# A change to a kernel

A Trainium2 kernel in raw Bass for eight cores. Each change is traced through the code before it is run; then its result is given, and at the end why.

## The inputs

From the reference program:

~~~python
D_MODEL = 1024
BATCH = 8
SEQ = 2048
DEPTH = 2
HEAD_DIM = 64
CONV_CH = D_MODEL // 4
LRU_WIDTH = D_MODEL // 4
LRU_HEADS = LRU_WIDTH // HEAD_DIM
ATT_WIDTH = D_MODEL // 2
ATT_HEADS = ATT_WIDTH // HEAD_DIM
D_MIX = CONV_CH + LRU_WIDTH + ATT_WIDTH
D_IN_PROJ = 2 * CONV_CH + 2 * LRU_WIDTH + 3 * ATT_WIDTH
IN_SPLITS = (CONV_CH, 2 * CONV_CH, 2 * CONV_CH + LRU_WIDTH, 2 * CONV_CH + 2 * LRU_WIDTH,
             2 * CONV_CH + 2 * LRU_WIDTH + ATT_WIDTH, 2 * CONV_CH + 2 * LRU_WIDTH + 2 * ATT_WIDTH)
CONV_KERNEL = 31
LRU_CONV_KERNEL = 4
LRU_C = 8.0
DILATED_PATTERNS = ((128, 1), (512, 4), (2048, 16))
ROPE_THETA = 10000.0
N_MEM = 256
MEM_HEADS = 4
MEM_HEAD_DIM = D_MODEL // MEM_HEADS
D_FF = 2816
FFN_CONV_KERNEL = 3
EPS = 1e-6
def setup_inputs(seed: int = 0) -> dict:
    key = jax.random.key(seed)
    ks = iter(jax.random.split(key, 40))
    L = DEPTH
    f32 = jnp.float32
    def nrm(shape, fan_in):
        return jax.random.normal(next(ks), shape, f32) * (fan_in ** -0.5)
    def gain(shape):
        return 1.0 + 0.05 * jax.random.normal(next(ks), shape, f32)
    def bias(shape):
        return 0.02 * jax.random.normal(next(ks), shape, f32)
    x = jax.random.normal(next(ks), (BATCH, SEQ, D_MODEL), f32)
    mem = jax.random.normal(next(ks), (BATCH, N_MEM, D_MODEL), f32)
    u = jax.random.uniform(next(ks), (L, LRU_WIDTH), f32, 0.9, 0.999)
    a0 = u ** (1.0 / LRU_C)
    lru_lambda = jnp.log(a0) - jnp.log1p(-a0)
    blk = LRU_WIDTH // LRU_HEADS
    return {
        "x": x,
        "mem": mem,
        "g_mix_pre": gain((L, D_MODEL)),
        "w_in": nrm((L, D_MODEL, D_IN_PROJ), D_MODEL),
        "conv_w": nrm((L, CONV_KERNEL, CONV_CH), CONV_KERNEL),
        "conv_b": bias((L, CONV_CH)),
        "conv_ln_g": gain((L, CONV_CH)),
        "conv_ln_b": bias((L, CONV_CH)),
        "lru_conv_w": nrm((L, LRU_CONV_KERNEL, LRU_WIDTH), LRU_CONV_KERNEL),
        "lru_conv_b": bias((L, LRU_WIDTH)),
        "lru_w_a": nrm((L, LRU_HEADS, blk, blk), blk),
        "lru_b_a": bias((L, LRU_WIDTH)),
        "lru_w_i": nrm((L, LRU_HEADS, blk, blk), blk),
        "lru_b_i": bias((L, LRU_WIDTH)),
        "lru_lambda": lru_lambda,
        "w_out": nrm((L, D_MIX, D_MODEL), D_MIX),
        "g_mix_post": gain((L, D_MODEL)),
        "g_mem_pre": gain((L, D_MODEL)),
        "g_mem_kv": gain((L, D_MODEL)),
        "w_mem_q": nrm((L, D_MODEL, D_MODEL), D_MODEL),
        "w_mem_kv": nrm((L, D_MODEL, 2 * D_MODEL), D_MODEL),
        "w_mem_o": nrm((L, D_MODEL, D_MODEL), D_MODEL),
        "g_mem_post": gain((L, D_MODEL)),
        "g_ffn_pre": gain((L, D_MODEL)),
        "w_up": nrm((L, D_MODEL, 2 * D_FF), D_MODEL),
        "ffn_conv_w": nrm((L, FFN_CONV_KERNEL, 2 * D_FF), FFN_CONV_KERNEL),
        "ffn_conv_b": bias((L, 2 * D_FF)),
        "w_down": nrm((L, D_FF, D_MODEL), D_FF),
        "g_ffn_post": gain((L, D_MODEL)),
    }
~~~

## The kernel

This version passes the check below. Parts that the changes do not touch are left out, as marked.

~~~python
import contextlib
import numpy as np
import concourse.bass as bass
import concourse.mybir as mybir
from concourse.bass_utils import run_bass_kernel_spmd
F32 = mybir.dt.float32
BF16 = mybir.dt.bfloat16
AF = mybir.ActivationFunctionType
ALU = mybir.AluOpType
S = 2048
D = 1024
NL = 2
TB = 512
NTB = 4
NMEM = 256
DFF = 2816
NGC = 22
HT = 1024
# ... lines 19 to 28 left out
NPAR = -(-_o // 8) * 8
W_IN_EXT = 2560
# ... lines 31 to 38 stand in the diff
    return slice(h * HT, (h + 1) * HT)
class Book:
# ... lines 41 to 47 left out
    def hit(self, sem, *events, by=1):
        self.count[sem] += by
        for e in events:
            self.spot[e] = (sem, self.count[sem])
        return self.handles[sem], by
    def due(self, engine, *events):
        args = []
        for e in events:
            if self.past is None:
                continue
            sem, value = self.past.spot[e]
            if self.seen.get((engine, sem), 0) < value:
                self.seen[(engine, sem)] = value
                args.append((self.handles[sem], value))
        return args
    def open_tile(self, tile, banks=1, hold=False, at=None):
        b = self.next_bank if at is None else at
        while at is None and b % banks or any(b + i in self.held for i in range(banks)):
            b = (b + 1) % 8
        self.next_bank = (b + banks) % 8
        emptied = []
        for i in range(b, b + banks):
            if i in self.in_bank and ("emptied", self.in_bank[i]) not in emptied:
                emptied.append(("emptied", self.in_bank[i]))
            self.in_bank[i] = tile
            if hold:
                self.held[i] = tile
        self.bank_of[tile] = b
        return b, emptied
    def close_tile(self, tile):
        self.held = {b: t for b, t in self.held.items() if t != tile}
    def bank(self, tile):
        return self.bank_of[tile] if self.past is None else self.past.bank_of[tile]
# ... lines 81 to 86 left out
    def slot(self, ring, key):
        return (self if self.past is None else self.past).slot_of.get((ring, key), 0)
class Weave:
    def __init__(self):
        self.sides = []
    def add(self, side, delay=0, every=1):
        one = [side, delay, every]
        self.sides.append(one)
        return one
# ... lines 96 to 98 left out
    def tick(self):
        for one in list(self.sides):
            if one[1] > 0:
                one[1] -= 1
            else:
                one[1] = one[2] - 1
                self.step(one)
    def finish(self, *some):
        for one in (some or list(self.sides)):
            while one in self.sides:
                self.step(one)
class Weights:
    def __init__(self):
        self.order = []
        for l in range(NL):
# ... lines 114 to 122 stand in the diff
        self.asked = 0
    def slot(self, w):
        return self.index[w] % 4
def program(nc, bk, wts, dr, sb, psum):
    ps = [psum[:, b * TB:(b + 1) * TB] for b in range(8)]
    XH, HH, PAR, MSK, MEAN, IDENT, CST = (sb[n] for n in ("XH", "HH", "PAR", "MSK", "MEAN", "IDENT", "CST"))
    SQY, SQX, RS, WS = (sb[n] for n in ("SQY", "SQX", "RS", "WS"))
    WV, VS, GW, CSN, RT, QT, KT, VR, PP, P2, OS, R2, CA = (
# ... lines 131 to 137 stand in the diff
    def par(l, name, i=0):
        c = PC[name] + i
        return PAR[:, l, c:c + 1]
    def pair(b):
        return psum[:, b * TB:b * TB + HT]
    def yf(h, c):
        return YFH[h][:, c, :] if c < 4 else YFX[h][:, c - 4, :]
# ... lines 145 to 151 stand in the diff
        for c in range(8):
            for w in bk.due("pe", ("consts",), ("sq", nm, c), *(emptied if c == 0 else [])):
                pe.wait_ge(*w)
            for tq in range(2):
                mm = pe.matmul(ps[b + tq], MEAN, SQY[:, bk.slot("sqy", (nm, c)), tbs(tq)], start=c == 0, stop=c == 7)
            mm.then_inc(*bk.hit("full", ("sq_used", nm, c), *([("full", tile)] if c == 7 else [])))
            yield
        bk.close_tile(tile)
    def pe_stat_x(pe, nm):
        tile = ("norm", nm)
        b, emptied = bk.open_tile(tile, 2, hold=True)
        for c in range(8):
            for tq in range(2):
                for w in bk.due("pe", ("consts",), ("sq", nm, c, tq), *(emptied if c == 0 else [])):
                    pe.wait_ge(*w)
                pe.matmul(ps[b + tq], MEAN, SQX[:, bk.slot("sqx", (nm, c, tq)), :], start=c == 0, stop=c == 7).then_inc(
                    *bk.hit("full", ("sq_used", nm, c, tq), *([("full", tile)] if c == 7 and tq == 1 else [])))
            yield
        bk.close_tile(tile)
# ... lines 171 to 173 left out
        slot, prev = bk.take("rs", 2, nm)
# ... lines 175 to 185 left out
    def act_pre(act, nm):
        l, kind, h = nm
        for c in range(8):
            for tq in range(2):
                slot, prev = bk.take("sqx", 4, (nm, c, tq))
                if nm == FIRST and tq:
                    continue
                for w in bk.due("act", x_made(nm, c), *[("sq_used", *key) for key in prev]):
                    act.wait_ge(*w)
                act.activation(out=SQX[:, slot, :], in_=XH[h][:, c, tbs(tq)], func=AF.Square).then_inc(
                    *bk.hit("sq", ("sq", nm, c, tq)))
            yield
        act_root(act, nm)
        yield
    FIRST = (0, "mix_pre", 0)
    def dve_first(dve):
        for c in range(8):
# ... lines 203 to 205 left out
            dve.tensor_tensor(out=SQX[:, bk.slot("sqx", (FIRST, c, 1)), :], in0=x, in1=x, op=ALU.mult).then_inc(
                *bk.hit("sqv", ("sq", FIRST, c, 1)))
    def x_made(nm, c):
        l, kind, h = nm
        if kind == "mix_pre":
            return ("x_in", h, c // 2) if l == 0 else ("x", (l - 1, "ffn_post", h), c)
# ... lines 212 to 218 stand in the diff
            for w in bk.due("dve", ("rs", nm), x_made(nm, c), *h_free(nm)):
                dve.wait_ge(*w)
            dve.scalar_tensor_tensor(out=HH[h][:, c, :], in0=XH[h][:, c, :], scalar=par(l, "g_" + kind, c),
                                     in1=RS[:, bk.slot("rs", nm), :], op0=ALU.mult, op1=ALU.mult).then_inc(
                *bk.hit("h", ("h", l, kind, c, h), *([("rs_used", nm)] if c == 7 else [])))
            yield
    def dve_post(dve, nm, src):
        l, kind, h = nm
        def scale(c):
            for w in bk.due("dve", ("rs", nm), ("y", l, kind, h, c)):
                dve.wait_ge(*w)
            dve.scalar_tensor_tensor(out=src(h, c), in0=src(h, c), scalar=par(l, "g_" + kind, c), in1=RS[:, bk.slot("rs", nm), :],
                                     op0=ALU.mult, op1=ALU.mult).then_inc(
# ... lines 232 to 241 left out
    def run(side):
        for _ in side:
            pass
    def pe_proj(pe, tile, w, rhs, events, used=False):
        b, emptied = bk.open_tile(tile)
        s = wts.slot(w)
        for kc in range(8):
# ... lines 249 to 251 left out
        mm.then_inc(*bk.hit("full", ("full", tile), *([("w_used", w)] if used else [])))
    def pe_half(pe, tile, w, rhs, events):
        b, emptied = bk.open_tile(tile, 2)
        s = wts.slot(w)
        for tq in range(2):
            for kc in range(8):
                for x in bk.due("pe", *((("w", w), *emptied) if kc + tq == 0 else ()), *events(kc)):
                    pe.wait_ge(*x)
                mm = pe.matmul(ps[b + tq], WS[:, s, kc, :], rhs(kc, tq), start=kc == 0, stop=kc == 7)
        mm.then_inc(*bk.hit("full", ("full", tile), ("w_used", w)))
# ... lines 262 to 268 left out
    def pool_feed(pool, last):
        while wts.asked <= min(last, len(wts.order) - 1):
            n = wts.asked
            w = wts.order[n]
            for x in bk.due("pool", *([("w_used", wts.order[n - 4])] if n >= 4 else [])):
                pool.wait_ge(*x)
            pool.dma_start(out=WS[:, n % 4, :, :], in_=w_source(w)).then_inc(*bk.hit("ws%d" % (n % 4), ("w", w), by=16))
            wts.asked += 1
# ... lines 277 to 281 left out
        for oc in range(8):
# ... lines 283 to 287 left out
        slot, prev = bk.take("sqy", 2, (nm, oc))
# ... lines 289 to 293 left out
        act.copy(out=dst(h, oc), in_=pair(bk.bank(tile))).then_inc(*bk.hit("y", tile, ("emptied", tile)))
    def act_proj_out(act, weave, l, kind, h, free):
        for oc in range(8):
            act_y(act, l, kind, h, oc, yt, free(oc))
            weave.tick()
# ... lines 299 to 304 left out
        for i, (g, tq) in enumerate(GROUPS):
# ... lines 306 to 328 left out
        b, emptied = bk.open_tile(tile)
        for kc in range(8):
# ... lines 331 to 333 left out
        mm.then_inc(*bk.hit("full", ("full", tile)))
# ... lines 335 to 362 left out
        for tq in range(2):
# ... lines 364 to 368 left out
                *bk.hit("bx", ("bx", l, ch, tb), ("emptied", tile)))
        for tq in range(2):
# ... lines 371 to 375 left out
                *bk.hit("bg", ("bg", l, ch, tb), ("emptied", tile)))
# ... lines 377 to 386 left out
        for i, (g, tq) in enumerate(GROUPS):
# ... lines 388 to 424 left out
        tb = 2 * h + tq
        n, slot = rotation(h, g, tq, qk)
        for i, (ab, cs) in enumerate(((0, 0), (1, 1), (0, 1), (1, 0))):
# ... lines 428 to 457 left out
        for tq in range(2):
# ... lines 459 to 476 left out
        for i, (g, tq) in enumerate(GROUPS):
# ... lines 478 to 514 left out
        return sum(len(range(S)[queries]) for _, queries in unit_parts(u))
# ... lines 516 to 536 left out
        b, emptied = bk.open_tile(tile, 2, at=2 * (t % 2))
# ... lines 538 to 550 left out
        mm.then_inc(*bk.hit("full", ("full", tile)))
# ... lines 552 to 571 left out
        src, _ = p_tile(l, u)
# ... lines 573 to 580 left out
        mm.then_inc(*bk.hit("full", ("pv_done", l, u), *([("full", tile)] if t in LAST else []),
                            *([("v_used", l, p, pat)] if m == 3 and i == 1 else [])))
    def pe_beside(pe, l, t):
        for tb in range(NTB):
# ... lines 585 to 611 left out
            mm.then_inc(*bk.hit("full", ("full", tile)))
    def pe_ln(pe, l, tb, kind):
        tile = (kind, l, tb)
        b, emptied = bk.open_tile(tile, at=7)
# ... lines 616 to 619 left out
        mm.then_inc(*bk.hit("full", ("full", tile)))
# ... lines 621 to 624 left out
        a, tq = n // 2, n % 2
        tile = ("lru", l, it, n)
        b, emptied = bk.open_tile(tile, at=6)
        for w in bk.due("pe", *emptied, ("gw", l), ("ub", l, it)):
            pe.wait_ge(*w)
        pe.matmul(ps[6], GW[:, 2 * a + ch, :], UB[:, tbs(tq)], start=True, stop=True).then_inc(*bk.hit("full", ("full", tile)))
# ... lines 631 to 655 left out
        for tb in range(NTB):
# ... lines 657 to 704 left out
        a, tq = n // 2, n % 2
        tile = ("lru", l, it, n)
# ... lines 707 to 709 left out
            *bk.hit("gate", ("gate_e", l, it, a), ("emptied", tile)))
# ... lines 711 to 739 left out
                    pool.tensor_copy(out=UB, in_=U).then_inc(*bk.hit("ub", ("ub", l, tb)))
# ... lines 741 to 744 left out
                    pool.tensor_copy(out=SQ[:, ch, :], in_=AC[tb % 2][:, ch, :]).then_inc(*bk.hit("sqp", ("mean_in", l, ch, tb)))
# ... lines 746 to 748 left out
                    pool.tensor_tensor(out=T1, in0=T2, in1=T2, op=ALU.mult).then_inc(*bk.hit("a2", ("a2", l, tb)))
# ... lines 750 to 754 left out
                        pool.tensor_tensor(out=SQ[:, 2 + ch, :], in0=a, in1=a, op=ALU.mult).then_inc(*bk.hit("sqp", ("norm_in", l, ch, tb)))
# ... lines 756 to 779 left out
        for at, name in ((8, "lru_b_a"), (10, "lru_b_i"), (12, "conv_ln_g"), (14, "conv_ln_b")):
# ... lines 781 to 784 left out
        for tb in range(NTB):
# ... lines 786 to 811 left out
        for tb in range(NTB):
# ... lines 813 to 833 left out
            dve.tensor_tensor(out=T3, in0=T3, in1=U, op=ALU.mult).then_inc(*bk.hit("lru", ("iu", l, it)))
# ... lines 835 to 837 left out
            dve.tensor_tensor(out=T3, in0=T3, in1=T1, op=ALU.mult).then_inc(*bk.hit("lru", ("biu", l, it)))
# ... lines 839 to 846 left out
                dve.tensor_copy(out=CST[:, 16:17], in_=T1[:, HT - 1:HT]).then_inc(*bk.hit("lru", ("carry", l, it)))
            dve.tensor_tensor(out=BG[:, ch, hts(hf)], in0=T1, in1=BG[:, ch, hts(hf)], op=ALU.mult).then_inc(*bk.hit("lru", ("lru_out", l, it)))
# ... lines 849 to 864 left out
        tb, ch = n // 2, n % 2
        before = [("full", ("conv", l, ch_, tb_)) for tb_, ch_ in [((n - 3) // 2, (n - 3) % 2)] if n >= 3]
# ... lines 867 to 874 left out
    def sp_values(sp, l, n):
        p, pat = n // 3, (2, 0, 1)[n % 3]
        slot, prev = bk.take("vr", 5, (p, pat)) if l == 0 else (bk.slot("vr", (p, pat)), [((n - 5) // 3, (2, 0, 1)[(n - 5) % 3])] if n >= 5 else [])
        before = [("v_used", l, *key) for key in prev]
# ... lines 879 to 890 left out
            src = src.rearrange("(k r) c -> k r c", k=128)
# ... lines 892 to 900 stand in the diff
        for c in range(8):
            for w in bk.due("pe", ("sq", nm, c), *(emptied if c == 0 else [])):
                pe.wait_ge(*w)
            mm = pe.matmul(ps[b][:, 0:NMEM], MEAN, SQX[:, bk.slot("sqx", (nm, c)), 0:NMEM], start=c == 0, stop=c == 7)
            mm.then_inc(*bk.hit("full", ("sq_used", nm, c), *([("full", ("norm", nm))] if c == 7 else [])))
            if c % 2:
# ... lines 907 to 981 stand in the diff
        for c in range(8):
            slot, prev = bk.take("sqx", 4, (nm, c))
            for w in bk.due("act", ("memx", l), *[("sq_used", *key) for key in prev]):
                act.wait_ge(*w)
            act.activation(out=SQX[:, slot, 0:NMEM], in_=MT[:, c, :], func=AF.Square).then_inc(*bk.hit("sq", ("sq", nm, c)))
            if c % 2:
# ... lines 988 to 1040 stand in the diff
            for w in bk.due("dve", ("rs", nm), ("memx", l)):
# ... lines 1042 to 1057 stand in the diff
    def conv_buf(gc, which):
        return (UU if which else GT)[:, gc % 2, :]
    def pe_up(pe, weave, l, h):
        for gc, which in UP:
# ... lines 1062 to 1064 left out
    def pe_down(pe, weave, l, h):
        at = {}
        for n, (oc, part) in enumerate(DOWN):
# ... lines 1068 to 1071 left out
            for tq in range(2):
                for i in range(HG):
                    gc = HG * part + i
# ... lines 1075 to 1077 left out
            mm.then_inc(*bk.hit("full", ("wd_used", l, n), *([("full", tile)] if part else [])))
# ... lines 1079 to 1081 left out
        for gc, which in UP:
            cc = gc + NGC * which
            tile = ("up", l, h, gc, which)
# ... lines 1085 to 1108 left out
        for oc in range(8):
# ... lines 1110 to 1116 left out
        for gc, which in UP:
            cc = gc + NGC * which
            tile = ("up", l, h, gc, which)
# ... lines 1120 to 1124 left out
                                     in1=out[:, 1:HT], op0=ALU.mult, op1=ALU.add).then_inc(*bk.hit("tap", ("tap", tile)))
# ... lines 1126 to 1129 left out
                *bk.hit("tap", ("conv", tile), ("emptied", tile)))
            weave.tick()
    def dve_fix(dve, l):
# ... lines 1133 to 1138 left out
        dve.tensor_tensor(out=FIX[:, :, 0], in0=FIX[:, :, 0], in1=w0, op=ALU.mult).then_inc(*bk.hit("fix", ("fix_a", l)))
# ... lines 1140 to 1142 left out
        dve.tensor_tensor(out=FIX[:, :, 0], in0=FIX[:, :, 0], in1=FIX[:, :, 2], op=ALU.add).then_inc(*bk.hit("fix", ("fix_b", l)))
        for w in bk.due("dve", ("fix_b", l)):
            dve.wait_ge(*w)
        for t in range(2):
            ins = dve.tensor_tensor(out=FIX[:, :, t], in0=FIX[:, :, t], in1=bias, op=ALU.add)
        ins.then_inc(*bk.hit("fix", ("fix", l)))
# ... lines 1149 to 1155 stand in the diff
            pool.wait_ge(*w)
        pool.dma_start(out=WD[:, n % 3, :, :], in_=dr["w_dn"][l, oc, :, HG * part:HG * part + HG, :]).then_inc(
            *bk.hit("wd%d" % (n % 3), ("wd", l, n), by=16))
    def pool_product(pool, l, h, gc):
# ... lines 1160 to 1167 stand in the diff
    def pool_ffn(pool, l, h):
        nd = len(DOWN)
        for gc in range(NGC):
# ... lines 1171 to 1181 left out
    with nc.Block() as block:
        @block.tensor
        def _(pe):
            weave = Weave()
            for l in range(NL):
# ... lines 1187 to 1189 left out
                weave.add(pe_stat_y(pe, (l, "mix_post", 0)), 1)
                kv = weave.add(pe_kv_stat(pe, l), 4)
# ... lines 1192 to 1213 stand in the diff
                weave.add(pe_stat_y(pe, (l, "ffn_post", 0)), 1)
                pe_down(pe, weave, l, 0)
# ... lines 1216 to 1223 left out
        def _(act):
            weave = Weave()
            for l in range(NL):
                for h in range(2):
                    act_project(act, weave, l, h)
                act_mix(act, l)
                weave.add(act_kv_norm(act, l), 3)
# ... lines 1231 to 1251 stand in the diff
                act_up(act, weave, l, 0)
                weave.finish()
# ... lines 1254 to 1262 left out
        def _(dve):
# ... lines 1264 to 1268 left out
            dve.memset(MEAN, 1.0 / D).then_inc(*bk.hit("consts", ("consts",)))
            for l in range(NL):
                for h in range(2):
                    dve_project(dve, weave, l, h)
                dve_mix(dve, l)
# ... lines 1274 to 1285 stand in the diff
                dve_fix(dve, l)
                run(dve_pre(dve, (l, "ffn_pre", 1)))
# ... lines 1288 to 1292 left out
            run(dve_post(dve, (NL - 1, "ffn_post", 1), yf))
        @block.gpsimd
# ... lines 1295 to 1301 stand in the diff
        def _(sp):
            for l in range(NL):
                sp.dma_start(out=PAR[:, l, :], in_=dr["par"][l]).then_inc(*bk.hit("setup_sp", ("par",), by=16))
            for c in range(8):
                sp.dma_start(out=XH[0][:, c, :], in_=dr["xT"][c * 128:(c + 1) * 128, hts(0)]).then_inc(
# ... lines 1307 to 1319 left out
def sbuf_map(nc):
    base = -(-nc.sbuf_base // 64) * 64
    t = {}
    def put(name, shape, dtype, offset):
        n = int(np.prod(shape[1:])) * (4 if dtype == F32 else 2)
        t[name] = nc.alloc_sbuf_tensor_at(name, shape, dtype, offset=offset)[:]
        return offset + n
# ... lines 1327 to 1372 left out
    o = put("R2", [128, 2, TB], F32, o)
# ... lines 1374 to 1387 stand in the diff
    put("YFX1", [128, 4, HT], F32, o)
    o = put("GT", [128, 2, HT], F32, o)
# ... lines 1390 to 1393 left out
def build_once(past):
    nc = bass.Bass("TRN2", target_bir_lowering=False)
    dr = {}
    for name, shape in (("xT", [D, S]), ("memT", [D, NMEM]), ("par", [NL, 128, NPAR]), ("w_in", [NL, W_IN_EXT // 128, 128, 8, 128]),
# ... lines 1398 to 1401 left out
        dr[name] = nc.dram_tensor(name, shape, F32, kind="ExternalInput").ap()
    dr["vd"] = nc.dram_tensor("vd", [4, S, 192], BF16).ap()
    dr["xd"] = nc.dram_tensor("xd", [2, 8, 128, HT], F32).ap()
    dr["outT"] = nc.dram_tensor("outT", [D, S], F32, kind="ExternalOutput").ap()
    with contextlib.ExitStack() as es:
        sb = sbuf_map(nc)
        psum = es.enter_context(nc.psum_tensor("psum", [128, 8 * TB], F32))
        handles = {s: es.enter_context(nc.semaphore("s_" + s)) for s in SEMAPHORES}
        bk = Book(handles, past)
# ... lines 1411 to 1413 left out
    _, past = build_once(None)
    nc, _ = build_once(past)
# ... lines 1416 to 1430 left out
def _prep_shared(inp):
    f = lambda a: np.ascontiguousarray(np.asarray(a, dtype=np.float32))
    w_in = f(inp["w_in"])
# ... lines 1434 to 1439 left out
    w_in_ext = np.ascontiguousarray(w_in[:, :, cols])
    assert w_in_ext.shape[2] == W_IN_EXT
    par = np.zeros((NL, 128, NPAR), np.float32)
# ... lines 1443 to 1457 left out
    gw = np.zeros((NL, 4, 128, 128), np.float32)
# ... lines 1459 to 1465 left out
    def tile_w(w):
# ... lines 1467 to 1474 stand in the diff
def kernel(**inputs):
# ... lines 1476 to 1488 left out
~~~

## The check

Each version is built for the chip and then run in the instruction-level simulator with its race detector on. The run must end, and the outputs must be finite and agree with the reference within bounds. A version can fail by a data race, a semaphore race, a deadlock, NaN or inf, wrong values, a read of memory that it has not written, or a refusal by the build. The simulator fills memory that was never written with NaN and refuses most reads of bytes that still belong to an earlier tile.

## Change 1, to the kernel above

~~~diff
--- before.py
+++ after.py
@@ -31,8 +31,8 @@
 SEMAPHORES = ["setup_sp", "setup_pool", "masks", "xin0", "xin1", "xin2", "xin3", "xin4", "sqv", "xst0", "xst1", "xre0", "xre1", "consts", "full", "sq", "rs", "h", "x",
               "y", "ynorm", "ws0", "ws1", "ws2", "ws3", "wv", "gw", "csn0", "csn1", "ones_v", "rope", "rot", "mv0", "mv1", "mv2", "mv3", "xf0", "xf1", "xf2", "vs", "vd0", "vd1",
               "vr0", "vr1", "vr2", "vr3", "vr4", "pexp", "o_out", "rinv", "attn", "diag", "glu_s", "glu", "conv", "ln", "silu",
-              "bx", "bg", "lam", "lamv", "u", "ub", "gate", "decay", "beta", "a2", "sqp", "lru", "memx", "memn", "km", "vm", "qm", "pm",
-              "den", "om", "ug", "halo", "tap", "gelu", "fix", "g", "wd0", "wd1", "wd2", "out"]
+              "bx", "bg", "lam", "lamv", "u", "ub", "gate", "decay", "beta", "a2", "sqp", "lru", "memx", "memn", "km", "vm", "pm",
+              "den", "pn", "am", "bm", "wk0", "wk1", "wq0", "wq1", "wo", "ug", "halo", "tap", "gelu", "fix", "g", "wd0", "wd1", "wd2", "out"]
 def tbs(tb):
     return slice(tb * TB, (tb + 1) * TB)
 def hts(h):
@@ -114,9 +114,7 @@
             for h in range(2):
                 self.order += [("in", l, h, i) for i in (4, 6, 8, 9, 10, 11, 5, 7, 12, 13, 14, 15, 2, 0, 3, 1)]
             self.order += [("out", l, h, oc) for h in range(2) for oc in range(8)]
-            self.order += [("mkv", l, oc) for oc in range(16)]
-            for h in range(2):
-                self.order += [("mq", l, h, oc) for oc in range(8)] + [("mo", l, h, oc) for oc in range(8)]
+            self.order += [("mq", l, j) for j in range(4)] + [("mo", l, j) for j in (0, 1, 2, 3, 6, 7)]
             for h in range(2):
                 self.order += [("up", l, h, gc, which) for gc in range(NGC) for which in range(2)]
         self.index = {w: n for n, w in enumerate(self.order)}
@@ -131,7 +129,7 @@
         sb[n] for n in ("WV", "VS", "GW", "CSN", "RT", "QT", "KT", "VR", "PP", "P2", "OS", "R2", "CA"))
     UPB, STG, X4, TAPS, EYE, SGT, AC, BG, BX, UB, U, T1, T2, T3 = (sb[n] for n in ("UPB", "STG", "X4", "TAPS", "EYE", "SGT", "AC", "BG", "BX", "UB", "U", "T1", "T2", "T3"))
     SQ = SQY.rearrange("p a t -> p (a t)").rearrange("p (a t) -> p a t", a=4)
-    YT, QM, MT, MN, KM, VM, PM, DN = (sb[n] for n in ("YT", "QM", "MT", "MN", "KM", "VM", "PM", "DN"))
+    MT, MN, KM, VM, AM, BM, PM, DN, WK, WQ, WO = (sb[n] for n in ("MT", "MN", "KM", "VM", "AM", "BM", "PM", "DN", "WK", "WQ", "WO"))
     G, WD, GT, UU, YFX, FIX = (sb[n] for n in ("G", "WD", "GT", "UU", "YFX", "FIX"))
     YFH = [HH[h].rearrange("p c t -> p (c t)").bitcast(F32).rearrange("p (c t) -> p c t", c=4) for h in range(2)]
     EPSAP, ONEAP = CST[:, 0:1], CST[:, 1:2]
@@ -145,7 +143,7 @@
     def mixed(kc):
         return CA[:, kc, :] if kc < 2 else (BG[:, kc - 2, :] if kc < 4 else QT[:, kc - 4, :])
     def yt(h, c):
-        return YT[:, c, :]
+        return YFH[h][:, c, :] if c < 4 else YFX[0][:, c - 4, :]
     def pe_stat_y(pe, nm):
         tile = ("norm", nm)
         b, emptied = bk.open_tile(tile, 2, hold=True)
@@ -212,7 +210,7 @@
         return ("x", (l, {"mem_pre": "mix_post", "ffn_pre": "mem_post"}[kind], h), c)
     def h_free(nm):
         l, kind, h = nm
-        return [("full", ("q", l, h, 7))] if kind == "ffn_pre" else []
+        return [("full", ("cs", l, h, 3, 1))] if kind == "ffn_pre" else []
     def dve_pre(dve, nm):
         l, kind, h = nm
         for c in range(8):
@@ -892,9 +890,6 @@
         dst = VR[:, slot, :, :]
         sp.dma_start(out=dst.rearrange("p (m r) c -> p m r c", m=4) if pat == 1 else dst, in_=src).then_inc(
             *bk.hit("vr%d" % slot, ("v_in", l, p, pat), by=16))
-    def CROSS(h):
-        return [(hd, 2 * h + tq) for hd in range(4) for tq in range(2)]
-    CROSSES = CROSS(0) + CROSS(1)
     def pe_kv_stat(pe, l):
         nm = (l, "kv", 0)
         b, emptied = bk.open_tile(("norm", nm), hold=True)
@@ -907,75 +902,90 @@
                 if c == 7:
                     bk.close_tile(("norm", nm))
                 yield
-    def pe_kv(pe, weave, l):
-        for oc in range(8):
-            tile = ("km", l, oc)
-            b, emptied = bk.open_tile(tile)
-            w_ = ("mkv", l, oc)
+    def w_tile(w):
+        if w[0] == "mq" and w[2] >= 4:
+            return WQ[:, w[2] - 4, :, :]
+        if w[0] == "mo" and w[2] in (4, 5):
+            return WO[:, w[2] - 4, :, :]
+        return WS[:, wts.slot(w), :, :]
+    def pe_kv(pe, l, name, i):
+        tile = (name, l, i)
+        b, emptied = bk.open_tile(tile)
+        for o in range(2):
+            oc = 2 * i + o
             for kc in range(8):
-                for w in bk.due("pe", ("w", w_), *emptied, ("memn", l, kc)):
+                for w in bk.due("pe", *emptied, ("wk", l, name, oc // 4), ("memn", l, kc)):
                     pe.wait_ge(*w)
-                mm = pe.matmul(ps[b][:, 0:NMEM], WS[:, wts.slot(w_), kc, :], MN[:, kc, :], start=kc == 0, stop=kc == 7)
-            mm.then_inc(*bk.hit("full", ("full", tile), ("w_used", w_)))
+                mm = pe.matmul(ps[b][:, NMEM * o:NMEM * o + NMEM], WK[:, oc, kc, :], MN[:, kc, :], start=kc == 0, stop=kc == 7)
+        mm.then_inc(*bk.hit("full", ("full", tile)))
+    def pe_a(pe, l, hd, d):
+        tile = ("am", l, hd, d)
+        b, emptied = bk.open_tile(tile, 2)
+        for dd in range(4):
+            for j in (2 * hd, 2 * hd + 1):
+                for w in bk.due("pe", *emptied, ("w", ("mq", l, j)), ("km", l, hd)):
+                    pe.wait_ge(*w)
+                mm = pe.matmul(ps[b + dd // 2][:, NMEM * (dd % 2):NMEM * (dd % 2) + NMEM], w_tile(("mq", l, j))[:, 4 * d + dd, :], KM[:, j, :],
+                               start=j % 2 == 0, stop=j % 2 == 1)
+        mm.then_inc(*bk.hit("full", ("full", tile), *([("w_used", ("mq", l, j)) for j in (2 * hd, 2 * hd + 1)] if d else [])))
+    def pe_b(pe, l, hd, kt):
+        tile = ("bm", l, 2 * hd + kt)
+        b, emptied = bk.open_tile(tile, 2)
+        for n in range(2):
+            for j in (2 * hd, 2 * hd + 1):
+                for w in bk.due("pe", *emptied, ("w", ("mo", l, j)), ("vm", l, hd)):
+                    pe.wait_ge(*w)
+                mm = pe.matmul(ps[b + n], VM[:, j, 128 * kt:128 * kt + 128], w_tile(("mo", l, j))[:, 4 * n:4 * n + 4, :].rearrange("p a c -> p (a c)"),
+                               start=j % 2 == 0, stop=j % 2 == 1)
+        mm.then_inc(*bk.hit("full", ("full", tile), *([("w_used", ("mo", l, j)) for j in (2 * hd, 2 * hd + 1)] if kt else [])))
+    def pe_scores_mem(pe, weave, l, h, hd):
+        for kt in range(2):
+            tile = ("cs", l, h, hd, kt)
+            b, emptied = bk.open_tile(tile, 2)
+            at = NMEM * hd + 128 * kt
+            for tq in range(2):
+                for dc in range(8):
+                    for w in bk.due("pe", *emptied, ("am", l, hd, dc // 4), ("h", l, "mem_pre", dc, h)):
+                        pe.wait_ge(*w)
+                    mm = pe.matmul(ps[b + tq], AM[:, dc, at:at + 128], HH[h][:, dc, tbs(tq)], start=dc == 0, stop=dc == 7)
+            mm.then_inc(*bk.hit("full", ("full", tile)))
             weave.tick()
-        for n in range(8):
-            tile = ("vm", l, n)
-            b, emptied = bk.open_tile(tile)
-            w_ = ("mkv", l, 8 + n)
-            for w in bk.due("pe", ("w", w_), *emptied):
-                pe.wait_ge(*w)
-            for mt in range(2):
-                for kc in range(8):
-                    mm = pe.matmul(ps[b][:, 128 * mt:128 * mt + 128], MN[:, kc, 128 * mt:128 * mt + 128], WS[:, wts.slot(w_), kc, :],
-                                   start=kc == 0, stop=kc == 7)
-            mm.then_inc(*bk.hit("full", ("full", tile), ("w_used", w_)))
-            weave.tick()
-    def pe_q(pe, weave, l, h):
-        for oc in range(8):
-            pe_half(pe, ("q", l, h, oc), ("mq", l, h, oc), lambda kc, tq: HH[h][:, kc, tbs(tq)], lambda kc: [("h", l, "mem_pre", kc, h)])
-            weave.tick()
-    def pe_cross(pe, weave, l, h):
-        late = None
-        for u in CROSS(h):
-            pe_cross_scores(pe, l, u)
-            if late is not None:
-                pe_cross_values(pe, l, late)
-            late = u
-            weave.tick()
-        pe_cross_values(pe, l, late)
-    def pe_cross_scores(pe, l, u):
-        hd, tb = u
-        for mt in range(2):
-            tile = ("cs", l, u, mt)
-            b, emptied = bk.open_tile(tile)
-            for dc in range(2):
-                for w in bk.due("pe", *emptied, ("km", l, 2 * hd + dc), ("qm", l, 2 * hd + dc, tb)):
+    def pe_den_mem(pe, l, h, hd):
+        tile = ("cd", l, h, hd)
+        b, emptied = bk.open_tile(tile, 2)
+        for kt in range(2):
+            for tq in range(2):
+                for w in bk.due("pe", *emptied, ("pm", l, h, hd, kt)):
                     pe.wait_ge(*w)
-                mm = pe.matmul(ps[b], KM[:, 2 * hd + dc, 128 * mt:128 * mt + 128], QM[:, 2 * hd + dc, tbs(tb)], start=dc == 0, stop=dc == 1)
-            mm.then_inc(*bk.hit("full", ("full", tile)))
-    def pe_cross_values(pe, l, u):
-        hd, tb = u
-        i = 2 * CROSSES.index(u)
-        tile = ("cd", l, u)
-        b, emptied = bk.open_tile(tile)
-        for mt in range(2):
-            for w in bk.due("pe", *emptied, ("pm", l, u, mt)):
-                pe.wait_ge(*w)
-            mm = pe.matmul(ps[b], MEAN, PM[:, (i + mt) % 4, :], start=mt == 0, stop=mt == 1)
+                mm = pe.matmul(ps[b + tq], MEAN, PM[:, 2 * hd + kt, tbs(tq)], start=kt == 0, stop=kt == 1)
         mm.then_inc(*bk.hit("full", ("full", tile)))
-        for dc in range(2):
-            tile = ("co", l, u, dc)
-            b, emptied = bk.open_tile(tile)
-            for mt in range(2):
-                for w in bk.due("pe", *emptied, *[("vm", l, n) for n in range(8)]):
+    def pe_s(pe, weave, l, h):
+        for hd in range(4):
+            pe_scores_mem(pe, weave, l, h, hd)
+            if hd:
+                pe_den_mem(pe, l, h, hd - 1)
+    def pe_y_part(pe, l, h, oc, kcs, b, emptied):
+        for tq in range(2):
+            for kc in kcs:
+                for w in bk.due("pe", *emptied, ("bm", l, kc), ("pn", l, h, kc // 2, kc % 2)):
                     pe.wait_ge(*w)
-                mm = pe.matmul(ps[b], VM[:, mt, 256 * hd + 128 * dc:256 * hd + 128 * dc + 128], PM[:, (i + mt) % 4, :],
-                               start=mt == 0, stop=mt == 1)
-            mm.then_inc(*bk.hit("full", ("full", tile)))
-    def pe_mo(pe, weave, l, h):
-        for oc in range(8):
-            pe_half(pe, ("y", l, "mem_post", h, oc), ("mo", l, h, oc), lambda kc, tq: QM[:, kc, tbs(2 * h + tq)],
-                    lambda kc: [("om", l, (kc // 2, 2 * h + tq), kc % 2) for tq in range(2)])
+                mm = pe.matmul(ps[b + tq], BM[:, kc, 128 * oc:128 * oc + 128], PM[:, kc, tbs(tq)], start=kc == 0, stop=kc == 7)
+        if kcs[-1] == 7:
+            mm.then_inc(*bk.hit("full", ("full", ("y", l, "mem_post", h, oc))))
+    def pe_y(pe, weave, l, h):
+        early = 3 if h else 0
+        at = {}
+        for kcs in ((0, 1, 2, 3), (4, 5), (6, 7)):
+            for oc in range(early):
+                if oc not in at:
+                    at[oc] = bk.open_tile(("y", l, "mem_post", h, oc), 2)
+                pe_y_part(pe, l, h, oc, kcs, *at[oc])
+                if kcs[-1] == 7:
+                    weave.tick()
+                if kcs[0] == 0 and oc == 0:
+                    pe_den_mem(pe, l, h, 3)
+        for oc in range(early, 8):
+            pe_y_part(pe, l, h, oc, range(8), *bk.open_tile(("y", l, "mem_post", h, oc), 2))
             weave.tick()
     def act_kv_norm(act, l):
         nm = (l, "kv", 0)
@@ -988,53 +998,44 @@
                 yield
         act_root(act, nm, NMEM)
         yield
-    def act_kv(act, weave, l):
-        for oc in range(8):
-            tile = ("km", l, oc)
-            for w in bk.due("act", ("full", tile)):
-                act.wait_ge(*w)
-            act.copy(out=KM[:, oc, :], in_=ps[bk.bank(tile)][:, 0:NMEM]).then_inc(*bk.hit("km", ("km", l, oc), ("emptied", tile)))
-            weave.tick()
-        for n in range(8):
-            tile = ("vm", l, n)
-            for w in bk.due("act", ("full", tile)):
-                act.wait_ge(*w)
-            act.copy(out=VM[:, :, 128 * n:128 * n + 128], in_=ps[bk.bank(tile)][:, 0:256].rearrange("p (m c) -> p m c", m=2)).then_inc(
-                *bk.hit("vm", ("vm", l, n), ("emptied", tile)))
-            weave.tick()
-    def act_q(act, weave, l, h):
-        for oc in range(8):
-            tile = ("q", l, h, oc)
-            for w in bk.due("act", ("full", tile)):
-                act.wait_ge(*w)
-            act.copy(out=QM[:, oc, hts(h)], in_=pair(bk.bank(tile))).then_inc(*bk.hit("qm", *[("qm", l, oc, 2 * h + tq) for tq in range(2)],
-                                                                                    ("emptied", tile)))
-            weave.tick()
-    def act_cross(act, weave, l, h):
-        late = None
-        for u in CROSS(h):
-            i = 2 * CROSSES.index(u)
-            for mt in range(2):
-                tile = ("cs", l, u, mt)
-                before = [("full", ("co", l, CROSSES[i // 2 - 2], dc)) for dc in range(2)] if i >= 4 else []
-                for w in bk.due("act", ("full", tile), *before):
+    def act_kv(act, l, name, i):
+        tile = (name, l, i)
+        for w in bk.due("act", ("full", tile)):
+            act.wait_ge(*w)
+        act.copy(out=(KM if name == "km" else VM)[:, 2 * i:2 * i + 2, :].rearrange("p a t -> p (a t)"), in_=ps[bk.bank(tile)]).then_inc(
+            *bk.hit(name, (name, l, i), ("emptied", tile)))
+    def act_a(act, l, hd, d):
+        tile = ("am", l, hd, d)
+        for w in bk.due("act", ("full", tile)):
+            act.wait_ge(*w)
+        act.copy(out=AM[:, 4 * d:4 * d + 4, NMEM * hd:NMEM * hd + NMEM], in_=pair(bk.bank(tile)).rearrange("p (a t) -> p a t", a=4)).then_inc(
+            *bk.hit("am", ("am", l, hd, d), ("emptied", tile)))
+    def act_b_mem(act, l, kc):
+        tile = ("bm", l, kc)
+        for w in bk.due("act", ("full", tile)):
+            act.wait_ge(*w)
+        act.copy(out=BM[:, kc, :], in_=pair(bk.bank(tile))).then_inc(*bk.hit("bm", ("bm", l, kc), ("emptied", tile)))
+    def act_s(act, weave, l, h):
+        for hd in range(4):
+            for kt in range(2):
+                tile = ("cs", l, h, hd, kt)
+                for w in bk.due("act", ("full", tile)):
                     act.wait_ge(*w)
-                act.activation(out=PM[:, (i + mt) % 4, :], in_=ps[bk.bank(tile)], func=AF.Exp, scale=1.0 / 16.0).then_inc(
-                    *bk.hit("pm", ("pm", l, u, mt), ("emptied", tile)))
-            if late is not None:
-                act_cross_den(act, l, late)
-            late = u
-            weave.tick()
-        act_cross_den(act, l, late)
-    def act_cross_den(act, l, u):
-        i = CROSSES.index(u)
-        tile = ("cd", l, u)
-        for w in bk.due("act", ("full", tile), *([("om", l, CROSSES[i - 2], 1)] if i >= 2 else [])):
-            act.wait_ge(*w)
-        act.activation(out=DN[:, i % 2, :], in_=ps[bk.bank(tile)], func=AF.Ln, scale=float(D)).then_inc(*bk.hit("den", ("den_ln", l, u), ("emptied", tile)))
-        for w in bk.due("act", ("den_ln", l, u)):
-            act.wait_ge(*w)
-        act.activation(out=DN[:, i % 2, :], in_=DN[:, i % 2, :], func=AF.Exp, scale=-1.0).then_inc(*bk.hit("den", ("den", l, u)))
+                act.activation(out=PM[:, 2 * hd + kt, :], in_=pair(bk.bank(tile)), func=AF.Exp, scale=1.0 / 16.0).then_inc(
+                    *bk.hit("pm", ("pm", l, h, hd, kt), ("emptied", tile)))
+                weave.tick()
+            if hd:
+                act_den_mem(act, l, h, hd - 1)
+    def act_den_mem(act, l, h, hd):
+        tile = ("cd", l, h, hd)
+        n = 4 * h + hd
+        for w in bk.due("act", ("full", tile), *([("pn", l, (n - 2) // 4, (n - 2) % 4, 1)] if n >= 2 else [])):
+            act.wait_ge(*w)
+        act.activation(out=DN[:, n % 2, :], in_=pair(bk.bank(tile)), func=AF.Ln, scale=float(D)).then_inc(
+            *bk.hit("den", ("den_ln", l, h, hd), ("emptied", tile)))
+        for w in bk.due("act", ("den_ln", l, h, hd)):
+            act.wait_ge(*w)
+        act.activation(out=DN[:, n % 2, :], in_=DN[:, n % 2, :], func=AF.Exp, scale=-1.0).then_inc(*bk.hit("den", ("den", l, h, hd)))
     def dve_kv_norm(dve, l):
         nm = (l, "kv", 0)
         for c in range(8):
@@ -1042,16 +1043,40 @@
                 dve.wait_ge(*w)
             dve.scalar_tensor_tensor(out=MN[:, c, :], in0=MT[:, c, :], scalar=par(l, "g_mem_kv", c), in1=RS[:, bk.slot("rs", nm), 0:NMEM],
                                      op0=ALU.mult, op1=ALU.mult).then_inc(*bk.hit("memn", ("memn", l, c), *([("rs_used", nm)] if c == 7 else [])))
-    def dve_cross(dve, weave, l, h):
-        for u in CROSS(h):
-            hd, tb = u
-            for dc in range(2):
-                tile = ("co", l, u, dc)
-                for w in bk.due("dve", ("full", tile), ("den", l, u)):
-                    dve.wait_ge(*w)
-                dve.tensor_tensor(out=QM[:, 2 * hd + dc, tbs(tb)], in0=ps[bk.bank(tile)], in1=DN[:, CROSSES.index(u) % 2, :],
-                                  op=ALU.mult).then_inc(*bk.hit("om", ("om", l, u, dc), ("emptied", tile)))
-            weave.tick()
+    def dve_share(dve, l, h, hd):
+        for kt in range(2):
+            for w in bk.due("dve", ("den", l, h, hd), ("pm", l, h, hd, kt)):
+                dve.wait_ge(*w)
+            p = PM[:, 2 * hd + kt, :]
+            dve.tensor_tensor(out=p, in0=p, in1=DN[:, hd % 2, :], op=ALU.mult).then_inc(*bk.hit("pn", ("pn", l, h, hd, kt)))
+    def some(side, n):
+        for _ in range(n):
+            next(side, None)
+    def pool_wk(pool, l, name, i, *before):
+        for w in bk.due("pool", *before):
+            pool.wait_ge(*w)
+        oc = 4 * i + 8 * (name == "vm")
+        pool.dma_start(out=WK[:, 4 * i:4 * i + 4, :, :], in_=dr["w_mkv"][l, oc:oc + 4].rearrange("a p k c -> p a k c")).then_inc(
+            *bk.hit("wk%d" % i, ("wk", l, name, i), by=16))
+    def pool_cross(pool, l):
+        pool_wk(pool, l, "km", 0, ("attn", l, 3, 3))
+        pool_feed(pool, wts.index[("out", l, 0, 5)])
+        pool_wk(pool, l, "km", 1)
+        pool_feed(pool, wts.index[("mq", l, 2)])
+        for i in range(2):
+            for w in bk.due("pool", ("full", ("y", l, "mix_post", 1, 7))):
+                pool.wait_ge(*w)
+            pool.dma_start(out=WQ[:, 2 * i:2 * i + 2, :, :], in_=dr["w_mq"][l, 4 + 2 * i:6 + 2 * i].rearrange("a p k c -> p a k c")).then_inc(
+                *bk.hit("wq%d" % i, *[("w", ("mq", l, 4 + 2 * i + j)) for j in range(2)], by=16))
+            pool_feed(pool, wts.index[("mq", l, 3)])
+        for i in range(2):
+            pool_wk(pool, l, "vm", i, ("full", ("km", l, 3)))
+        pool_feed(pool, wts.index[("mo", l, 3)])
+        for w in bk.due("pool", ("full", ("am", l, 3, 1))):
+            pool.wait_ge(*w)
+        pool.dma_start(out=WO, in_=dr["w_mo"][l, 4:6].rearrange("a p k c -> p a k c")).then_inc(
+            *bk.hit("wo", *[("w", ("mo", l, j)) for j in (4, 5)], by=16))
+        pool_feed(pool, wts.index[("up", l, 0, 0, 0)] + 3)
     UP = [(gc, which) for gc in range(NGC) for which in range(2)]
     DOWN = [(0, 0), (1, 0), (0, 1), (1, 1)] + [(oc, part) for oc in range(2, 8) for part in range(2)]
     HG = NGC // 2
@@ -1149,7 +1174,7 @@
     def pool_wd(pool, l, n):
         oc, part = DOWN[n % len(DOWN)]
         if n == 0:
-            before = [("y_used", l, "mem_post", 1, 7)]
+            before = [("full", ("y", l, "mem_post", 1, 7))]
         else:
             before = [("wd_used", l, n - 3)] if n >= 3 else []
         for w in bk.due("pool", *before):
@@ -1160,8 +1185,6 @@
         before = []
         if gc == 0:
             before = [("full", ("y", l, "ffn_post", 0, 7))] if h else []
-        if h == 0 and gc == 16:
-            before = [("y_used", l, "mem_post", 1, c) for c in range(8)]
         for w in bk.due("pool", ("gelu", l, h, gc), ("conv", ("up", l, h, gc, 1)), *before):
             pool.wait_ge(*w)
         pool.tensor_tensor(out=G[:, gc, :], in0=conv_buf(gc, 0), in1=conv_buf(gc, 1), op=ALU.mult).then_inc(*bk.hit("g", ("g", l, h, gc)))
@@ -1192,22 +1215,33 @@
                 pe_proj_out(pe, weave, l, "out", "mix_post", 0, mixed)
                 weave.finish(kv)
                 weave.add(pe_stat_y(pe, (l, "mix_post", 1)), 1)
-                pre = weave.add(pe_stat_x(pe, (l, "mem_pre", 0)), 4)
+                pre = weave.add(pe_stat_x(pe, (l, "mem_pre", 0)), 3)
                 pe_proj_out(pe, weave, l, "out", "mix_post", 1, mixed)
-                pe_kv(pe, weave, l)
-                weave.finish(pre)
-                pre = weave.add(pe_stat_x(pe, (l, "mem_pre", 1)), 1)
-                pe_q(pe, weave, l, 0)
+                for i in range(4):
+                    pe_kv(pe, l, "km", i)
+                    weave.tick()
                 weave.finish()
-                pe_cross(pe, weave, l, 0)
+                for hd in range(4):
+                    for d in range(2):
+                        pe_a(pe, l, hd, d)
+                weave.add(pe_stat_x(pe, (l, "mem_pre", 1)), 2)
+                pe_s(pe, weave, l, 0)
+                for i in range(4):
+                    pe_kv(pe, l, "vm", i)
+                    weave.tick()
+                    if i == 0:
+                        pe_den_mem(pe, l, 0, 3)
+                weave.finish()
+                for kc in range(8):
+                    pe_b(pe, l, kc // 2, kc % 2)
                 weave.add(pe_stat_y(pe, (l, "mem_post", 0)), 1)
-                pe_mo(pe, weave, l, 0)
-                pre = weave.add(pe_stat_x(pe, (l, "ffn_pre", 0)), 4)
-                pe_q(pe, weave, l, 1)
-                pe_cross(pe, weave, l, 1)
-                weave.add(pe_stat_y(pe, (l, "mem_post", 1)), 1)
-                pe_mo(pe, weave, l, 1)
-                weave.finish(pre)
+                pe_y(pe, weave, l, 0)
+                weave.add(pe_stat_x(pe, (l, "ffn_pre", 0)), 3)
+                pe_s(pe, weave, l, 1)
+                weave.finish()
+                weave.add(pe_stat_y(pe, (l, "mem_post", 1)), 3)
+                pe_y(pe, weave, l, 1)
+                weave.finish()
                 weave.add(pe_stat_x(pe, (l, "ffn_pre", 1)), 6, 3)
                 pe_up(pe, weave, l, 0)
                 weave.finish()
@@ -1231,21 +1265,33 @@
                 act_proj_out(act, weave, l, "mix_post", 0, lambda c: [])
                 weave.finish()
                 act_root(act, (l, "mix_post", 0))
-                weave.add(act_pre(act, (l, "mem_pre", 0)), 3)
-                act_proj_out(act, weave, l, "mix_post", 1, lambda c: [("y_used", l, "mix_post", 0, c)])
+                weave.add(act_pre(act, (l, "mem_pre", 0)), 2)
+                act_proj_out(act, weave, l, "mix_post", 1, lambda c: [("y_used", l, "mix_post", 0, c)] if c >= 4 else [])
                 weave.add(act_root_side(act, (l, "mix_post", 1)))
-                act_kv(act, weave, l)
+                for i in range(4):
+                    act_kv(act, l, "km", i)
+                    weave.tick()
                 weave.finish()
-                weave.add(act_pre(act, (l, "mem_pre", 1)))
-                act_q(act, weave, l, 0)
+                for hd in range(4):
+                    for d in range(2):
+                        act_a(act, l, hd, d)
+                weave.add(act_pre(act, (l, "mem_pre", 1)), 1)
+                act_s(act, weave, l, 0)
+                for i in range(4):
+                    act_kv(act, l, "vm", i)
+                    weave.tick()
+                    if i == 0:
+                        act_den_mem(act, l, 0, 3)
                 weave.finish()
-                act_cross(act, weave, l, 0)
-                act_proj_out(act, weave, l, "mem_post", 0, lambda c: [("y_used", l, "mix_post", 1, c)])
+                for kc in range(8):
+                    act_b_mem(act, l, kc)
+                act_proj_out(act, weave, l, "mem_post", 0, lambda c: [("y_used", l, "mix_post", 1, c)] if c >= 4 else [])
                 weave.add(act_root_side(act, (l, "mem_post", 0)))
-                weave.add(act_pre(act, (l, "ffn_pre", 0)), 3)
-                act_q(act, weave, l, 1)
-                act_cross(act, weave, l, 1)
-                act_proj_out(act, weave, l, "mem_post", 1, lambda c: [("y_used", l, "mem_post", 0, c)])
+                weave.add(act_pre(act, (l, "ffn_pre", 0)), 2)
+                act_s(act, weave, l, 1)
+                weave.finish()
+                act_den_mem(act, l, 1, 3)
+                act_proj_out(act, weave, l, "mem_post", 1, lambda c: [("y_used", l, "mem_post", 0, c)] if c >= 4 else [])
                 weave.finish()
                 weave.add(act_root_side(act, (l, "mem_post", 1)), 1)
                 weave.add(act_pre(act, (l, "ffn_pre", 1)), 5, 3)
@@ -1274,12 +1320,21 @@
                 dve_kv_norm(dve, l)
                 for h in range(2):
                     run(dve_post(dve, (l, "mix_post", h), yt))
-                    run(dve_pre(dve, (l, "mem_pre", h)))
-                dve_cross(dve, weave, l, 0)
-                run(dve_post(dve, (l, "mem_post", 0), yt))
-                weave.add(dve_pre(dve, (l, "ffn_pre", 0)), 3)
-                dve_cross(dve, weave, l, 1)
-                weave.finish()
+                    if h == 0:
+                        run(dve_pre(dve, (l, "mem_pre", 0)))
+                for hd in range(4):
+                    dve_share(dve, l, 0, hd)
+                run(dve_pre(dve, (l, "mem_pre", 1)))
+                post, pre = dve_post(dve, (l, "mem_post", 0), yt), dve_pre(dve, (l, "ffn_pre", 0))
+                some(post, 4)
+                dve_share(dve, l, 1, 0)
+                some(post, 2)
+                dve_share(dve, l, 1, 1)
+                run(post)
+                dve_share(dve, l, 1, 2)
+                some(pre, 4)
+                dve_share(dve, l, 1, 3)
+                run(pre)
                 weave.add(dve_post(dve, (l, "mem_post", 1), yt), 3, 3)
                 dve_up(dve, weave, l, 0)
                 weave.finish()
@@ -1295,7 +1350,7 @@
         def _(pool):
             for l in range(NL):
                 pool_project(pool, l)
-                pool_feed(pool, wts.index[("up", l, 0, 0, 0)] + 3)
+                pool_cross(pool, l)
                 for h in range(2):
                     pool_ffn(pool, l, h)
         @block.sync
@@ -1374,14 +1429,18 @@
     o = put("AC1", [128, 2, TB], F32, o)
     put("EYE", [128, 32], BF16, o)
     t["AC"] = [t["AC0"], t["AC1"]]
-    o = put("QM", [128, 8, S], BF16, z)
-    o = put("YT", [128, 8, HT], F32, o)
-    put("PM", [128, 4, TB], BF16, o)
-    o = put("MT", [128, 8, NMEM], F32, o)
-    put("DN", [128, 2, TB], F32, o)
+    put("WQ", [128, 4, 8, 128], BF16, z)
+    o = put("PM", [128, 8, HT], BF16, z)
+    o = put("AM", [128, 8, 4 * NMEM], BF16, o)
     o = put("MN", [128, 8, NMEM], BF16, o)
+    put("WO", [128, 2, 8, 128], BF16, o)
     o = put("KM", [128, 8, NMEM], BF16, o)
-    put("VM", [128, 2, D], BF16, o)
+    o = put("VM", [128, 8, NMEM], BF16, o)
+    o += 4 * HT * 4
+    put("WK", [128, 8, 8, 128], BF16, o)
+    o = put("BM", [128, 8, D], BF16, o)
+    put("DN", [128, 2, HT], F32, o)
+    put("MT", [128, 8, NMEM], F32, o)
     o = put("G", [128, NGC, HT], BF16, z)
     o = put("YFX0", [128, 4, HT], F32, o)
     o = put("WD", [128, 3, NGC // 2, 128], BF16, o)
@@ -1467,8 +1526,8 @@
         L_, K_, N_ = w.shape
         return np.ascontiguousarray(w.reshape(L_, K_ // 128, 128, N_ // 128, 128).transpose(0, 3, 2, 1, 4))
     return {
-        "par": par, "w_in": tile_w(w_in_ext), "gw": gw, "w_out": tile_w(f(inp["w_out"])), "w_mq": tile_w(f(inp["w_mem_q"])),
-        "w_mkv": tile_w(f(inp["w_mem_kv"])), "w_mo": tile_w(f(inp["w_mem_o"])), "w_up": tile_w(f(inp["w_up"])),
+        "par": par, "w_in": tile_w(w_in_ext), "gw": gw, "w_out": tile_w(f(inp["w_out"])), "w_mq": np.ascontiguousarray(f(inp["w_mem_q"]).transpose(0, 2, 1)).reshape(NL, 8, 128, 8, 128),
+        "w_mkv": tile_w(f(inp["w_mem_kv"])), "w_mo": f(inp["w_mem_o"]).reshape(NL, 8, 128, 8, 128), "w_up": tile_w(f(inp["w_up"])),
         "w_dn": tile_w(f(inp["w_down"])), "cos": cosT, "sin": sinT, "msk": msk,
         "ident": np.concatenate([np.eye(128, dtype=np.float32), np.tile(np.eye(32, dtype=np.float32), (4, 1))], axis=1),
     }
~~~

### Trace

1. The hunks in order.
- Semaphores: `qm`, `om` go; `pn`, `am`, `bm`, `wk0/1`, `wq0/1`, `wo` arrive.
- `Weights.order`: `mkv` and per-half `mq`/`mo` go; `mq` 0-3 and `mo` 0,1,2,3,6,7 are fed once per layer.
- `yt` moves from YT to `YFH[h]` (HH bytes) and `YFX[0]`; `h_free` names a `cs` tile.
- PE: `pe_kv`, `pe_a`, `pe_b`, `pe_scores_mem`, `pe_den_mem`, `pe_y`. ACT: matching copies, Exp, Ln. DVE: `dve_share`. Pool: `pool_wk`, `pool_cross`.
- Waits in `pool_wd` and `pool_product` change; the engine programs are reordered; the SBUF map changes; the host lays out `w_mq` and `w_mo` anew.

2. Semaphore total: the list now has 93 names. That is under the 256 on the core, of which some are reserved, so it should fit.

3. Bytes from z. PM 0-16K, WQ 0-8K, AM 16-32K, MN 32-36K, KM and WO 36-40K, VM 40-44K, a 16K gap at 44-60K, WK and BM 60-76K, DN and MT 76-84K. G is 22·1024·2 = 44K, so YFX0 is exactly 44-60K, the gap. The old chain also ended at 84K, so space does not grow.

4. Do early writes land on buffers that the second output projection still reads (`mixed`: CA, BG, QT)? MN (32-36K) and YFX0 (44-60K) fall inside the old YT (32-64K), which was written during the same projection. PM and AM wait for work behind that projection on PE, WQ for its last tile. WK (60-76K) is loaded after `("attn", l, 3, 3)`, on old YT, MT and MN bytes. MT moves to 76-84K, formerly KM and VM. The attention map and the MT load's wait are left out, so this one place is not decided by printed lines.

5. Algebra. `w_mq` is transposed, so tile j is [feature, 8, 128 inputs]; `pe_a` contracts features j = 2hd, 2hd+1 with `KM[:, j, :]`, giving [128 inputs, 256 tokens]. For d=1, dd=3 the target is `ps[b+1]` columns 256-511, and `act_a` reads the pair as a=4, t=256 into `AM[:, 4:8, ...]`. `pe_b` contracts `VM[:, j, 128kt:]` with row block j of `w_mo`, N=512, into one bank per n. `pe_y` sums eight kc, (head, token half). MEAN with `scale=float(D)` gives the plain sum. Shapes and values agree.

6. Two groups share a bank in `pe_a` and `pe_kv`. The PSUM page says a first matmul clears flags over the whole bank but leaves data. dd=0 is finished before dd=1 starts, so nothing later accumulates onto it. In `pe_y(1)` the open groups have separate bank pairs. Closed.

7. Weight ring. `mo` 0 to 3 wait for `w_used` of `mq` 0 to 3, hit by `pe_a` at d=1. `mo` 6, 7 wait for `mo` 0, 1, hit by `pe_b` at kt=1. `up` 0 to 3 wait for `mo` 2, 3, 6, 7. The members with no slot (`mq` 4-7, `mo` 4, 5) go through `w_tile` to WQ and WO, so `wts.slot` is not called for them.

8. Pool order. km0 load, `out` feed, km1 load, `mq` 0-2, WQ after `("full", ("y", l, "mix_post", 1, 7))`, `mq` 3, vm loads after `("full", ("km", l, 3))`, `mo`, WO after `("full", ("am", l, 3, 1))`. Could PE wait on a load queued behind something that PE has yet to do? The first wait names DVE's `attn`, each later one PE work, all needing only earlier loads. WO overwrites KM only after the last `pe_a`. The vm load overwrites WK after km 3, which read both halves, so wk0 goes 16 to 32 with its first value already consumed.

9. PM and DN reuse. `act_s(1)` writes PM after `full` of a `cs(1)` tile, which PE issues after `pe_y(0)`; the tensor page says matmuls end in program order. `dve_share` overwrites PM in place after `den`, itself after the denominator matmuls. DN slot n%2 equals hd%2 since 4h is even, and Ln waits for `pn` of n-2. BM over WK: `bm` tiles follow all vm matmuls. DN over MT: the cd tile follows `memn`, the last MT read. All closed.

10. HH as y storage. `act_y` for `mem_post` h writes HH[h] after a PE tile issued behind `cs(l,h,3,1)`. `dve_pre` writes bf16 chunk c over y chunk c//2, whose x event is at most chunk c. YFX0 chunks 4-7 wait for the previous `y_used`. Sound.

11. Deadlock in the first half. During `pe_s(0)`, PE tick k does stat chunk k-3, ACT tick k does chunk k-2 and needs PE chunk k-4, made at PE tick k-1. At k=8 ACT makes chunk 6, needing PE chunk 4 from tick 7. One pair is held and three rotate. vm 0 then carries chunk 6 on PE and chunk 7 on ACT; the root follows vm 1. No cycle.

12. Second half. ACT tick k makes `ffn_pre` chunk k-3, PE chunk k-4. `some(post, 4)` precedes `share(1,0)`, whose `den` comes after ACT tick 4, needing x chunk 1; `share(1,1)` follows two more steps and needs chunk 3. The generator's exact yields are partly left out, but the margin is there. ACT finishes the `ffn_pre` root before `act_den_mem(1,3)`, so `some(pre, 4)` can run ahead of `share(1,3)`.

13. `pe_y(1)` banks: oc0 at p, cd at p+1, oc1 at p+2, oc2 at p+3: eight banks. oc3 returns to p once oc0 is copied. The stat opens p+1 at the fourth tick and waits for square 0. ACT oc2, needing SQY slot 0, waits for that stat step, which needs only oc0 copied. oc5 then takes p+3 after oc2; oc7 skips the held pair and takes p+2. It moves on.

14. Removed FFN waits. G ends at 44K, so it no longer touches the y chunks. PM, AM, KM, VM under G were last read by PE before `up`, and the product waits for `gelu` and `conv` behind `up`. WD (60K on) overlaps BM, and waits for the last mem_post `full`. GT and UU over BM and DN are written after `up` tiles.

15. Operands: Pool touches only SBUF and DRAM and its casting DMAs go through its own queue; DVE products read two SBUF operands, all 128 partitions. Legal.

16. Forecast: no printed line shows a fault. The riskiest access is the early WK and MT fill, closed for WK by the wait on `("attn", l, 3, 3)`, and for MT only by unprinted lines. A pass is expected; a race there is the main alternative.

Verdict before the run: it passes the check (chance of passing: 76 in 100).

### Result

The version passed the check. It also gave the right result on a Trainium2 chip.

## Why change 1 passed

A near version deadlocked:

~~~text
DeadlockException: Deadlock detected!
simulate(): machine quiescent with 5 timeline(s) still parked — deadlock:
  Core 0: ACT waits for PE, PE waits for ACT.
  Core 0: ACT is stuck at I-14546 (EventSemaphore, just before kernel.py:289): s_full (Sem114) is 438 and must be >= 439. PE I-4286 (Matmult, kernel.py:972) would add 1, but comes 28 instructions after I-4258, where PE is stuck; 785 more instructions would add to it.
  Core 0: PE is stuck at I-4258 (EventSemaphore, just before kernel.py:972): s_y (Sem119) is 24 and must be >= 25. ACT I-14548 (TensorCopy, kernel.py:292) would add 1, but comes 2 instructions after I-14546, where ACT is stuck; 71 more instructions would add to it.
[cut]
~~~

From that version to this one:

~~~diff
--- before.py
+++ after.py
@@ -1239,5 +1239,6 @@
                 weave.add(pe_stat_x(pe, (l, "ffn_pre", 0)), 3)
                 pe_s(pe, weave, l, 1)
-                weave.add(pe_stat_y(pe, (l, "mem_post", 1)), 1)
+                weave.finish()
+                weave.add(pe_stat_y(pe, (l, "mem_post", 1)), 3)
                 pe_y(pe, weave, l, 1)
                 weave.finish()
@@ -1289,4 +1290,5 @@
                 weave.add(act_pre(act, (l, "ffn_pre", 0)), 2)
                 act_s(act, weave, l, 1)
+                weave.finish()
                 act_den_mem(act, l, 1, 3)
                 act_proj_out(act, weave, l, "mem_post", 1, lambda c: [("y_used", l, "mem_post", 0, c)] if c >= 4 else [])
~~~

The easiest place to break is the start of `pe_y` for half 1. With `early = 3`, three two-bank `y` tiles stay open, and `pe_den_mem(pe, l, h, 3)` opens a fourth pair after `oc` 0's first part. PSUM has eight banks, so all four pairs must be free of holds.

`pe_stat_x` opens its pair with `hold=True` and starts after three ticks; the eight ticks of `pe_s` give chunks 0 to 4. The added PE `weave.finish()` runs chunks 5 to 7, so `close_tile` releases the pair.

The near version lacks it: one pair stays held, `oc` 0, the denominator and `oc` 1 take the others, and `oc` 2 returns to `oc` 0's pair. That fits the message. `s_y` 24 is three eight-tile projections, so 25 is the copy of `oc` 0. ACT waits for `oc` 0's `full`, which PE I-4286 would give only after stuck I-4258: from the first part of `oc` 2, 24 matmuls and four `pn` waits make the 28 instructions to the last matmul of `oc` 0.

The ACT `weave.finish()` is needed too: ACT's eight ticks leave chunks 6, 7 and the root, and PE's finish needs the squares of chunks 6 and 7 before PE issues the tile that `act_den_mem(act, l, 1, 3)` awaits; the root in turn needs PE's finished statistics (one finish alone: not run). The deciding rule comes from the code: `open_tile` skips held banks, and a reused bank waits for its former tile's `emptied`.

The trace in hindsight. The forecast was right. Step 13 decided it: `oc0 at p, cd at p+1, oc1 at p+2, oc2 at p+3: eight banks` recounts correctly. It does not name the PE `weave.finish()` that makes the fourth pair available; the near run shows that this line matters. Step 12 does use the ACT finish, through the `ffn_pre` root. One clause of step 8 is wrong, though its conclusion stands: `km` tile 3 reads only `WK` chunks 6 and 7, and the first half was read by `km` 0 and 1, which come earlier on PE. Step 4's MT fill and step 12's exact `dve_post` yields rested on left-out lines. The pass settles both doubts for the simulator, and the separate chip run gave the right result.

To carry over. When several accumulation tiles stay open across passes, count their PSUM pairs together with any held statistics tile still unfinished at that point. Then check that the engine feeding that tile finishes it before waiting on work queued behind it.
